# A change to a kernel

A Trainium2 kernel in raw Bass. Each change is traced through the code before it is run; then its result is given, and at the end why.

## The inputs

From the reference program:

~~~python
D_MODEL = 1024
BATCH = 1
SEQ = 512
DEPTH = 2
DEC_BATCH = 1
DEC_SEQ = 32
PAST_LEN = 128
CHUNK = 64
N_EVEN = (DEPTH + 1) // 2
N_ODD = DEPTH // 2
EPS = 1e-6
NEG_INF = -1e30
A_WIDTH = D_MODEL // 2
A_CONV = 3
B_HEADS = 8
B_KV_HEADS = 2
B_HEAD_DIM = 64
IDX_HEADS = 8
IDX_DIM = 32
TOPK_MAX = 256
Q_BLOCK = 128
REL_BUCKETS = 32
REL_MAX_DIST = 128
RNN_WIDTH = D_MODEL
RNN_BLOCKS = 8
RNN_BLOCK = RNN_WIDTH // RNN_BLOCKS
C_CONV = 4
RG_C = 8.0
MEM_LEN = 256
X_HEADS = 4
X_HEAD_DIM = D_MODEL // X_HEADS
D_FF = 2816
F_CONV = 3
EVEN_SIZES = (A_WIDTH, A_WIDTH, A_WIDTH, B_HEADS * B_HEAD_DIM, B_KV_HEADS * B_HEAD_DIM,
              B_KV_HEADS * B_HEAD_DIM, IDX_HEADS * IDX_DIM, IDX_DIM, IDX_HEADS)
EVEN_IN = 3 * A_WIDTH + B_HEADS * B_HEAD_DIM + 2 * B_KV_HEADS * B_HEAD_DIM + IDX_HEADS * IDX_DIM + IDX_DIM + IDX_HEADS
EVEN_OUT = A_WIDTH + B_HEADS * B_HEAD_DIM
kernel_name = "hybrid_streaming_conv_dsa_rglru_step"
~~~

The reference program's inputs, by name, type and shape:

~~~text
x_prompt: float32 [1, 512, 1024]
x_sample: float32 [1, 32, 1024]
cache_b_k: float32 [1, 1, 128, 2, 64]
cache_b_v: float32 [1, 1, 128, 2, 64]
cache_b_kidx: float32 [1, 1, 128, 32]
state_a_conv: float32 [1, 1, 2, 512]
state_c_conv: float32 [1, 1, 3, 1024]
state_c_h: float32 [1, 1, 1024]
state_ffn_conv: float32 [2, 1, 2, 2816]
cache_mem_k: float32 [2, 1, 256, 4, 256]
cache_mem_v: float32 [2, 1, 256, 4, 256]
mem_prompt: float32 [1, 256, 1024]
rel_table: float32 [32, 8]
g_mix: float32 [2, 1024]
w_in_even: float32 [1, 1024, 2600]
a_conv_w: float32 [1, 3, 512]
b_q_norm: float32 [1, 64]
b_k_norm: float32 [1, 64]
w_out_even: float32 [1, 1024, 1024]
w_in_odd: float32 [1, 1024, 2048]
c_conv_w: float32 [1, 4, 1024]
c_conv_b: float32 [1, 1024]
c_w_a: float32 [1, 8, 128, 128]
c_b_a: float32 [1, 1024]
c_w_i: float32 [1, 8, 128, 128]
c_b_i: float32 [1, 1024]
c_lambda: float32 [1, 1024]
w_out_odd: float32 [1, 1024, 1024]
g_mem: float32 [2, 1024]
g_x: float32 [2, 1024]
w_xq: float32 [2, 1024, 1024]
w_xk: float32 [2, 1024, 1024]
w_xv: float32 [2, 1024, 1024]
x_q_norm: float32 [2, 256]
x_k_norm: float32 [2, 256]
w_xo: float32 [2, 1024, 1024]
g_ffn: float32 [2, 1024]
w_up: float32 [2, 1024, 5632]
f_conv_w: float32 [2, 3, 2816]
f_conv_b: float32 [2, 2816]
w_down: float32 [2, 2816, 1024]
~~~

## The kernel

This version passes the check below. Parts that the changes do not touch are left out, as marked.

~~~python
import math
from contextlib import ExitStack
import numpy as np
import concourse.bass as bass
from concourse import mybir
P = 128
PROMPT, GAP, SAMPLE = 512, 4, 32
SS = PROMPT
T = SS + SAMPLE
H = T // 2
GS = PROMPT + GAP
TG = GS + SAMPLE
HP = PROMPT // 2
D, KT = 1024, 8
PAST = 128
DEPTH = 2
HEADS, HD, IDX_HEADS, IDX_DIM = 8, 64, 8, 32
XHEADS, MEM = 4, 256
FF_T, HALF_T = 22, 11
# ... lines 20 to 58 left out
C0, T0, COLS = {}, {}, []
_c = _t = 0
for _name, _n, _cols in PHASES:
    C0[_name], T0[_name] = _c, _t
# ... lines 63 to 65 left out
N_CHUNKS, N_EVICTS = _c, _t
# ... lines 67 to 72 left out
def parts(c, cols, halved=False):
# ... lines 74 to 78 left out
BIAS_OFF = {0: 384, 1: 256, 2: 128, 3: 0, 4: 256}
IDX_GROUPS = [(j, half) for j in TOPK_TILES for half in range(2)]
TOPK_ROUNDS = [(j, r) for j in TOPK_TILES for r in range(QTILES[j][4])]
UNITS = [(j, n, t) for j in range(4) for t in range(4) for n in range(2)] + [(4, n, None) for n in range(2)]
PAIRS = len(UNITS) // 2
# ... lines 84 to 91 stand in the diff
THIRD_SLOTS = {2, *(T0[_p] + 2 for _p in ("xq0", "up0a", "xq1", "up1a"))}
FOURTH_SLOTS = {3: 0, T0["up0a"] + 3: 2, T0["up1a"] + 3: 5}
PAR_FIRST = PAR["bq"][0]
XUNITS = [0, 1, 2, 4, 3]
VALUES_AT = [0, 1, 3, 2, 4]
# ... lines 97 to 112 left out
def build(nc, a, o, scratch, bands):
    ctx = ExitStack()
    with ctx:
        def at(name, shape, dt, offset):
            return nc.alloc_sbuf_tensor_at(name, shape, dt, offset=offset)
# ... lines 118 to 122 left out
        def pack(start, limit, items):
            out = []
            for name, shape, dt in items:
                out.append(at(name, shape, dt, start))
                start += size(shape, dt)
            assert start <= limit, (items[0][0], start, limit)
            return out
        tile_b = size([P, T], F32)
        X_AT = 16512
        XHL_AT = X_AT + KT * T * 4
        HHL_AT = XHL_AT + 2 * KT * T * 4
        HALF_B = size([P, HALF_T, T], F32)
        W_AT = HHL_AT + 2 * HALF_B
        C_AT = W_AT + 6 * CHUNK_MAX * 4
        END = 229344
        X = at("X", [P, KT, T], F32, X_AT)
        XH, XL = pack(XHL_AT, HHL_AT, [("XH", [P, KT, T], F32R), ("XL", [P, KT, T], F32R)])
        HH, HL = pack(HHL_AT, W_AT, [("HH", [P, HALF_T, T], F32R), ("HL", [P, HALF_T, T], F32R)])
# ... lines 141 to 149 left out
        M_AT = C_AT + sum(size(s, d) for _, s, d in consts)
        RSTD, PR, CST, CQ, CSTB, RM, RMC, SP, NSP, SPT, HB, GQ, FST, AST, CSTATE, HST, STAT, WARM = pack(C_AT, M_AT, consts)
        IDENT, ONES_D, ONES_X, ONES_B = (CST[:, 128 * i:128 * i + 128] for i in range(4))
        SPREAD, SPREAD_K, MEAN_Q, MEAN_K = CQ[:, 0:128], CQ[:, 128:256], CQ[:, 256:288], CQ[:, 288:320]
        S_AT = M_AT + 4 * 8192
        MK, MV, CK, CV = pack(M_AT, S_AT, [("MK", [P, 8, MEM], F32), ("MV", [P, 2, D], F32), ("CK", [P, 8, MEM], F32),
                                           ("CV", [P, 2, D], F32)])
        MRAW = at("MRAW", [P, 8, MEM], F32, M_AT)
        SQ, SQA, STD = pack(S_AT, END, [("SQ", [P, 2, T], F32), ("SQA", [P, T], F32), ("STD", [P, T], F32)])
        S2 = S_AT + size([P, 2, T], F32) + 2 * tile_b
# ... lines 160 to 163 left out
        EB = at("EB", [P, 8, 512], F32, M_AT + 2 * 8192)
        BT, OH, RT, MSQ = pack(M_AT + 2 * 8192, S_AT, [("BT", [8, 640], F32), ("OH", [32, 640], F32),
                                                       ("RT", [32, 8], F32), ("MSQ", [P, 8, MEM], F32)])
        EBS = at("EBS", [P, 2, PAST + SAMPLE], F32, XHL_AT + 32768)
# ... lines 168 to 171 left out
        QSQ = at("QSQ", [P, 4, T], F32, HHL_AT + HALF_B)
        KSQ, KSA, KST, KRC = pack(HTAIL, HHL_AT + HALF_B, [("KSQ", [P, 2, MEM], F32), ("KSA", [P, 2, MEM], F32),
                                                           ("KST", [P, MEM], F32), ("KRC", [P, MEM], F32)])
        KWB = at("KWB", [P, T], F32, HTAIL + 2208)
        PTS = at("PTS", [P, 2, 2, 4, 4, P], F32, XHL_AT)
        MH = [at("MH0", [P, 8, MEM], F32R, HHL_AT + A_TILES * T * 4), at("MH1", [P, 8, MEM], F32R, M_AT + 2 * 8192)]
# ... lines 178 to 184 stand in the diff
            (f"RA{m}", [P, T], F32) for m in range(3)])
        RA = [ra[:] for ra in RA] + [at(f"RA{3 + 3 * i}", [P, 3, T], F32, (HTAIL, LTAIL)[i])[:, n, :] for i in range(2) for n in range(3)]
# ... lines 187 to 192 stand in the diff
        AX = nc.alloc_psum_tensor("AX", [P, 4, 512], F32)
        PSB = PS[:].rearrange("p s h n -> p (s h) n")
        def score_bank(s, h):
            return PS[:, s % 2, h, :] if s else AX[:, 2 + h, :]
        def query_mean_at(u):
            return 2 if u % 4 == 3 else 0
        def cross_out(s):
# ... lines 200 to 206 stand in the diff
            return tiles[:, 0:8, SS:T].rearrange("p (h d) q -> p d h q", d=2)
        def banks(t, slot):
            if isinstance(t, int) and t in THIRD_SLOTS:
                return AX[:, 2:4, :]
            if isinstance(t, int) and t in FOURTH_SLOTS:
                return AX[:, 0:2, :]
            return PS[:, slot, :, :]
        def sem(name):
            return ctx.enter_context(nc.semaphore(name))
        raw_landed = [sem("raw_landed0"), sem("raw_landed1")]
        hi_done, lo_done, chunk_done, evicted = sem("hi_done"), sem("lo_done"), sem("chunk_done"), sem("evicted")
        cq_landed = sem("cq_landed")
        par_landed, cst_landed, bias_in_landed = sem("par_landed"), sem("cst_landed"), sem("bias_in_landed")
        x_landed = [sem(f"x_landed{i}") for i in range(KT // 2)]
        mem_landed, kv_landed, cache_landed, out_stored = sem("mem_landed"), sem("kv_landed"), sem("cache_landed"), sem("out_stored")
        band_out, band_in, sample_band_in = sem("band_out"), sem("band_in"), sem("sample_band_in")
        v_step = sem("v_step")
        xh_ready, xl_ready, sq_ready, sq_summed = sem("xh_ready"), sem("xl_ready"), sem("sq_ready"), sem("sq_summed")
        warm_in, warm_out, par_rest_landed = sem("warm_in"), sem("warm_out"), sem("par_rest_landed")
        ssq_done, std_ready, std_read = sem("ssq_done"), sem("std_ready"), sem("std_read")
        q_sq, q_mm, q_std, q_spread, q_out = sem("q_sq"), sem("q_mm"), sem("q_std"), sem("q_spread"), sem("q_out")
        value_out = sem("value_out")
        mk_sq, mk_sum, mk_mm, mk_std, mk_read, mk_out = (sem("mk_sq"), sem("mk_sum"), sem("mk_mm"), sem("mk_std"),
                                                         sem("mk_read"), sem("mk_out"))
        hn_sq, hn_sum, hn_mm, hn_std, hn_out = sem("hn_sq"), sem("hn_sum"), sem("hn_mm"), sem("hn_std"), sem("hn_out")
        msq_ready, msum_ready, mssq_mm, mstd_ready = sem("msq_ready"), sem("msum_ready"), sem("mssq_mm"), sem("mstd_ready")
        rmt_done, rmc_ready, mh_ready, ml_ready = sem("rmt_done"), sem("rmc_ready"), sem("mh_ready"), sem("ml_ready")
        band_mm, band_vec, ki_ready, wt_done, wq_ready = sem("band_mm"), sem("band_vec"), sem("ki_ready"), sem("wt_done"), sem("wq_ready")
        vt_mm, vt_ready, idx_mm, relu_done, idx_sum = sem("vt_mm"), sem("vt_ready"), sem("idx_mm"), sem("relu_done"), sem("idx_sum")
        r2_ready, yc_tap = sem("r2_ready"), sem("yc_tap")
        mb_ready, yc_ready, yh_even, yl_even = sem("mb_ready"), sem("yc_ready"), sem("yh_even"), sem("yl_even")
        qk_done, lg_ready, exp_done, p_ready = sem("qk_done"), sem("lg_ready"), sem("exp_done"), sem("p_ready")
# ... lines 239 to 245 stand in the diff
        rxh, rxl, gates_read = sem("rxh"), sem("rxl"), sem("gates_read")
        ig_used, decay_ready, root_ready, scanned, last_kept = sem("ig_used"), sem("decay_ready"), sem("root_ready"), sem("scanned"), sem("last_kept")
        gelu2, ry, ryh, ryl = sem("gelu2"), sem("ry"), sem("ryh"), sem("ryl")
        k1_sq, k1_sum, k1_mm, k1_std, k1_out = sem("k1_sq"), sem("k1_sum"), sem("k1_mm"), sem("k1_std"), sem("k1_out")
        def par(name, i=0, n=1):
            if isinstance(i, int):
                return PR[:, PAR[name][0] + i:PAR[name][0] + i + n]
            return PR[:, bass.ds(i + PAR[name][0], n)]
# ... lines 254 to 264 left out
        def _(sp):
            def load(c, src, cols, parity):
                if not isinstance(c, int) or c >= 2:
                    sp.wait_ge(lo_done, c * 2 - 2)
                sp.dma_start(WRAW[parity][:, 0:cols], src).then_inc(raw_landed[parity], 16)
            def stream(ph, first=0, last=None):
                c0 = C0[ph] + first
                with sp.Fori(0, ((LEN[ph] if last is None else last) - first) // 2) as i:
                    for k in range(2):
                        load(i * 2 + (c0 + k), a["w_" + ph][i * 2 + (first + k)], COLS[c0 + k], (c0 + k) % 2)
            def store(dst, src):
                sp.dma_start(dst, src).then_inc(out_stored, 16)
                return 1
# ... lines 278 to 290 left out
            sp.dma_start(KTT[:, PROMPT:PROMPT + PAST], a["cache_k"]).then_inc(kv_landed, 16)
            for g in range(4):
                sp.dma_start(KI[32 * g:32 * g + 32, PROMPT:PROMPT + PAST], a["cache_ki"]).then_inc(kv_landed, 16)
# ... lines 294 to 315 left out
            sp.wait_ge(chunk_done, C0["mv0"])
# ... lines 317 to 324 left out
            for l in range(DEPTH):
                if l == 1:
                    for i, cols in enumerate(ODD_COLS):
                        c = C0["odd"] + i
                        kind, m = ODD_WORK[i]
                        src = a["w_mv1"][m] if kind == "value" else a["w_odd"][ODD.index((kind, m)), :, 0:cols]
                        load(c, src, cols, c % 2)
# ... lines 332 to 348 stand in the diff
                for half in "ab":
                    stream(f"up{l}{half}")
                    stream(f"down{l}{half}")
                sp.wait_ge(gb_ready, FF_T * (l + 1))
                n += store(o["f_state"][l], FST[:])
                sp.wait_ge(out_stored, 16 * n)
# ... lines 355 to 360 stand in the diff
            def lo(c, cols, parity, halved=False):
                cuts = parts(None, cols, halved)
                for n, first, last in cuts:
# ... lines 364 to 373 stand in the diff
                    n += 1
                if n == 0:
                    lo(c, COLS[c], c % 2, halved)
                    c += 1
                    continue
# ... lines 379 to 384 left out
        def _(act):
            def hi(c, parity, cols, turn):
                act.wait_ge(raw_landed[parity], turn * 16 + 16)
                if not isinstance(c, int) or c >= 2:
                    act.wait_ge(chunk_done, c - 1)
                cuts = parts(c if isinstance(c, int) else None, cols)
                for _, first, last in cuts:
                    act.activation(WHI[parity][:, first:last], WRAW[parity][:, first:last],
                                   ACT.Copy).then_inc(hi_done, 2 // len(cuts))
            def ahead(c):
                if c + 2 < N_CHUNKS:
                    hi(c + 2, c % 2, COLS[c + 2], (c + 2) // 2)
            def norm_tile(norm, m, k):
# ... lines 398 to 400 left out
                act.activation(XH[:, m, :], X[:, m, :], ACT.Copy, scale=par(g, m + g0)).then_inc(xh_ready, 1)
                act.activation(SQ[:, k, :], X[:, m, :], ACT.Square).then_inc(sq_ready, 1)
            def std_free(use):
                at_ = STD_USES.index(use)
                if at_:
                    act.wait_ge(std_read, at_)
            def std(norm):
                act.wait_ge(ssq_done, norm + 1)
                std_free(("n", norm))
                act.activation(halves(STD[:]), AX[:, 0:2, 0:H], ACT.Sqrt, bias=par("eps")).then_inc(std_ready, 1)
            def head_square(u, src, ready):
                act.wait_ge(evicted, ready)
                if u:
                    act.wait_ge(hn_mm, u)
                act.activation(SQ[:], src, ACT.Square).then_inc(hn_sq, 1)
            def head_std(u):
                act.wait_ge(hn_mm, u + 1)
                std_free(("h", u))
                at_ = query_mean_at(u)
                act.activation(halves(STD[:]), AX[:, at_:at_ + 2, 0:H], ACT.Sqrt, bias=par("eps")).then_inc(hn_std, 1)
# ... lines 421 to 536 left out
            def evict_pt(u):
# ... lines 538 to 543 left out
                if j < 4:
                    src = AX[:, u % 2, 0:kb * P].rearrange("p (k q) -> p k q", q=P)
                    act.activation(PTS[:, j % 2, n, 0:kb, t, :], src, ACT.Copy).then_inc(pt_read, 1)
# ... lines 547 to 551 left out
            def evict_o(j):
# ... lines 553 to 555 left out
                act.activation(HH[:, 4:8, q0:q0 + nq], src, ACT.Copy).then_inc(yh_even, 1)
            for p in range(PAIRS + 4):
# ... lines 558 to 561 left out
                for u in (2 * p, 2 * p + 1):
                    if 2 <= p < PAIRS + 2:
                        evict_pt(u - 4)
                    if p < PAIRS:
# ... lines 566 to 568 left out
                        act.activation(logits(u)[:, 0:nk], logits(u)[:, 0:nk], ACT.Exp, scale=-1.0,
                                       bias=STAT[:, 0, u:u + 1], accum_out=STAT[:, 1, u:u + 1]).then_inc(exp_done, 1)
            for m in range(LEN["out_even"]):
# ... lines 572 to 574 left out
                if m < XHEADS:
                    key_square(m)
                if 1 <= m < XHEADS + 1:
                    key_std(m - 1)
            def cross(l):
                c0, u0, t0 = C0[f"xq{l}"], HN0[f"xq{l}"], T0[f"xq{l}"]
# ... lines 581 to 616 stand in the diff
                    if u < 4:
                        act.activation(HH[:, 2 * u:2 * u + 2, 0:PROMPT], cross_out(s), ACT.Copy).then_inc(xyh, 1)
                    else:
# ... lines 620 to 641 stand in the diff
                ph = f"up{l}{half}"
                c0, t0, f0 = C0[ph], T0[ph], HALF_T * "ab".index(half)
                q0 = FF_T * l + f0
                def tile(f, between, first=False):
                    act.wait_ge(gb_ready, f + (q0 + 1))
                    act.activation(YB[:], GB[:, 4:4 + TG], ACT.Identity, scale=par("f_w", f * 3 + (3 * q0 + 2)),
                                   bias=par("f_b", f + q0)).then_inc(gconv0, 1)
# ... lines 649 to 655 left out
                    act.activation(HH[:, f, :], H32[:], ACT.Copy).then_inc(hh_ready, 1)
# ... lines 657 to 665 left out
            def softplus():
                act.activation(SP[:], par("lam", 0, 8), ACT.Abs).then_inc(lam_a, 1)
                act.wait_ge(lam_a, 1)
                act.activation(SP[:], SP[:], ACT.Exp, scale=-1.0).then_inc(lam_a, 1)
            def odd_layer():
                c0, t0 = C0["odd"], T0["odd"]
                def first_tap(m):
                    act.wait_ge(evicted, t0 + ODD.index(("conv", m)) + 1)
                    act.activation(TB[:], RCV[:, 4:4 + TG], ACT.Identity, scale=par("c_w", 4 * m + 3),
                                   bias=par("c_b", m)).then_inc(rconv0, 1)
                    act.wait_ge(rconv0, 2 * m + 1)
                    act.activation(RCV[:, GS + 1:GS + 4], par("c_hist", 4 * m, 3), ACT.Copy).then_inc(rconv0, 1)
                def conv_high(m):
                    act.wait_ge(rx_ready, m + 1)
                    act.activation(HH[:, m, :], RB[:, m, :], ACT.Copy).then_inc(rxh, 1)
                def gate_tanh(m):
                    act.wait_ge(chunk_done, ODD_C[next(item for item in GATES_BEHIND if GATES_BEHIND[item] == m)] + 1)
                    act.activation(halves(RA[m]), AX[:, 0:2, 0:H], ACT.Tanh, scale=0.5,
                                   bias=HB[:, m:m + 1]).then_inc(gates_read, 1)
                    if m:
                        act.wait_ge(ig_used, m)
                    act.activation(halves(RIG), AX[:, 2:4, 0:H], ACT.Tanh, scale=0.5,
                                   bias=HB[:, 8 + m:9 + m]).then_inc(gates_read, 1)
# ... lines 689 to 709 left out
                def memory_values(ch):
                    act.wait_ge(chunk_done, MVC[1][4 * ch + 3] + 1)
                    for mb in range(2):
                        ins = act.activation(MV[:, mb, 512 * ch:512 * ch + 512], AX[:, 2 + mb, :], ACT.Copy,
                                             scale=RMC[:, mb:mb + 1])
# ... lines 715 to 790 left out
        def _(pe):
# ... lines 792 to 796 left out
            def chunk(c, parity, t, slot, kt, rh, rl, ready=None, base=0, skip=0, halfway=None, behind=None,
# ... lines 798 to 824 left out
                ins.then_inc(chunk_done, 1)
# ... lines 826 to 837 left out
            def mean_square(norm):
                pe.wait_ge(sq_summed, 8 * norm + 8)
                if HN_BEFORE[norm]:
                    pe.wait_ge(hn_std, HN_BEFORE[norm])
# ... lines 842 to 847 stand in the diff
                    pe.wait_ge(hn_std, u)
                at_ = query_mean_at(u)
                if at_:
                    pe.wait_ge(xexp, 4 + 20 * (u // 4))
                for i in range(2):
                    ins = pe.matmul(AX[:, at_ + i, 0:H], ONES_X, SQA[:, i * H:(i + 1) * H], start=True, stop=True)
                ins.then_inc(hn_mm, 1)
# ... lines 855 to 912 left out
            def query_means():
# ... lines 914 to 916 left out
                for i in range(2):
                    cols = slice(i * H, i * H + H)
# ... lines 919 to 1027 left out
            def memory_mean(hd):
# ... lines 1029 to 1031 left out
                pe.matmul(AX[:, hd % 2, 0:MEM], ONES_X, KSA[:, hd % 2, :], start=True, stop=True).then_inc(mk_mm, 1)
# ... lines 1033 to 1037 left out
            def cross(l):
                c0, t0, u0 = C0[f"xq{l}"], T0[f"xq{l}"], HN0[f"xq{l}"]
                norm = READS[f"xq{l}"]
                b = 5 * l
                def scores(s):
                    u = XUNITS[s]
                    if s == 0 and l:
                        pe.wait_ge(xyl, b)
                    if s in (1, 2):
# ... lines 1047 to 1061 stand in the diff
                    ins.then_inc(xs_done, 1)
                def turn(s):
                    px = (PX0, PX1)[s % 2]
# ... lines 1065 to 1070 stand in the diff
                        for mb in range(2):
                            if XUNITS[s] < 4:
                                ins = pe.transpose(AX[:, mb, P * i:P * i + P], px[:, i, P * mb:P * mb + P], IDENT)
# ... lines 1074 to 1104 stand in the diff
                    if first == 0:
                        pe.wait_ge(lo_done, c * 2 + 2)
                        pe.wait_ge(evicted, t - 1)
                    for k in range(first, last):
# ... lines 1109 to 1114 left out
                    if last == KT:
                        ins.then_inc(chunk_done, 1)
                for m in range(8):
                    chunk(c0 + m, (c0 + m) % 2, t0 + m, (t0 + m) % 2, KT, XH, XL, xl_ready if m == 0 else None, 8 * norm)
                    if m == 0:
                        mean_square(norm)
                    if m in (2, 4, 6):
                        head_mean(u0 + m // 2 - 1)
# ... lines 1123 to 1139 stand in the diff
                values(2)
                out_part(0, 0, 4)
                values(4)
                out_part(0, 4, 6)
# ... lines 1144 to 1147 left out
            def odd_layer():
# ... lines 1149 to 1158 left out
                def key_mean(p):
# ... lines 1160 to 1162 left out
                    pe.matmul(odd_key_mean(p), ONES_X, SQA[:, 0:512], start=True, stop=True).then_inc(k1_mm, 1)
# ... lines 1164 to 1195 left out
        def _(dve):
            steps = Steps()
            def link(ins):
                ins.then_inc(v_step, 1)
                dve.wait_ge(v_step, steps.next())
# ... lines 1201 to 1232 left out
            def head_rstd(u, cols):
                dve.wait_ge(hn_std, u + 1)
                dve.reciprocal(SQA[:, 0:cols], STD[:, 0:cols]).then_inc(std_read, 1)
                dve.wait_ge(std_read, STD_USES.index(("h", u)) + 1)
# ... lines 1237 to 1301 left out
            for u in range(5):
# ... lines 1303 to 1306 left out
                if u == 0:
                    dve.wait_ge(wt_done, 1)
                    scale = float(IDX_HEADS * IDX_DIM) ** -0.5
# ... lines 1310 to 1417 left out
            for p in range(PAIRS + 4):
                if p in (3, VALUE_TURNS):
                    memory_values(int(p > 3))
                for u in (2 * p, 2 * p + 1):
                    if u < len(UNITS):
                        j, n, t = UNITS[u]
                        nk, b0 = QTILES[j][3], BIAS_OFF[j]
                        bias = EB[:, 4 * n + t, b0:b0 + nk] if j < 4 else EBS[:, n, :]
# ... lines 1426 to 1433 left out
                if p in TILE_END:
# ... lines 1435 to 1438 left out
                    dve.tensor_tensor(HL[:, 4:8, q0:q0 + nq], src, HHf[:, 4:8, q0:q0 + nq], ALU.subtract).then_inc(yl_even, 1)
# ... lines 1440 to 1448 left out
            def residual(ph, behind=None):
                c0, t0, norm = C0[ph], T0[ph], FEEDS.get(ph)
                def tile(m, k):
                    dve.wait_ge(chunk_done, m + (c0 + 1))
                    dve.tensor_tensor(halves(X[:, m, :]), PS[:, (t0 + k) % 2, :, 0:H], halves(X[:, m, :]), ALU.add).then_inc(evicted, 1)
# ... lines 1454 to 1468 left out
            for m in range(LEN["out_even"]):
                dve.wait_ge(chunk_done, C0["out_even"] + m + 1)
# ... lines 1471 to 1474 left out
                if m < XHEADS:
                    key_sum(m)
                if 2 <= m < XHEADS + 2:
                    key_head(m - 2)
# ... lines 1479 to 1484 stand in the diff
                                                       SQA[:], ALU.mult, ALU.mult)
                    ins.then_inc(hn_out, 1)
# ... lines 1487 to 1492 stand in the diff
                    dve.wait_ge(xexp, 4 * (b + s) + 4)
                    if XUNITS[s] == 4:
                        link(dve.reciprocal(STAT[:, 3, 4 * s:4 * s + 1], STAT[:, 3, 4 * s:4 * s + 1]))
                        dve.tensor_scalar(px[:, 0, :], px[:, 0, :], STAT[:, 3, 4 * s:4 * s + 1], None, ALU.mult).then_inc(xp, 1)
# ... lines 1497 to 1499 left out
                    dve.tensor_tensor(px[0:nq, :, :], px[0:nq, :, :], rs.unsqueeze(2).to_broadcast([nq, 4, MEM]),
                                      ALU.mult).then_inc(xp, 1)
                def maximum(s):
                    nq = P if XUNITS[s] < 4 else SAMPLE
                    dve.wait_ge(xs_done, b + s + 1)
# ... lines 1505 to 1516 stand in the diff
                    if u < 4:
                        dve.tensor_tensor(HL[:, 2 * u:2 * u + 2, 0:PROMPT], cross_out(s), HHf[:, 2 * u:2 * u + 2, 0:PROMPT],
                                          ALU.subtract).then_inc(xyl, 1)
                    else:
                        dve.tensor_tensor(sample_tiles(HL), by_part(cross_out(s)), sample_tiles(HHf),
                                          ALU.subtract).then_inc(xyl, 1)
                for hd in range(XHEADS):
                    evict(c0 + 2 * hd, t0 + 2 * hd, (t0 + 2 * hd) % 2, QX[:, 2 * hd, :])
# ... lines 1525 to 1551 stand in the diff
                ph = f"up{l}{half}"
                c0, t0, f0 = C0[ph], T0[ph], HALF_T * "ab".index(half)
                q0 = FF_T * l + f0
                if half == "a":
                    link(dve.memset(GB[:, 0:4], 0.0))
                    link(dve.memset(GB[:, GS + 4 - GAP:GS + 4], 0.0))
                    rstd(READS[ph])
                def pair(f):
# ... lines 1560 to 1571 left out
                    dve.wait_ge(chunk_done, f * 2 + (c0 + 2))
                    dve.tensor_tensor(halves(H32[:]), banks(f * 2 + (t0 + 1), (t0 + 1) % 2)[:, :, 0:H], halves(H32[:]), ALU.mult).then_inc(evicted, 1)
                    dve.wait_ge(hh_ready, f + (q0 + 1))
                    dve.tensor_tensor(HL[:, f, :], H32[:], HHf[:, f, :], ALU.subtract).then_inc(hl_ready, 1)
# ... lines 1576 to 1767 left out
def kernel(**inputs):
# ... lines 1769 to 1783 left out
    def cols(v):
# ... lines 1785 to 1823 left out
    odd = _chunks(f["w_in_odd"][0], KT)
# ... lines 1825 to 1835 left out
    ins = {k: nc.dram_tensor(f"in_{k}", v.shape, mybir.dt.from_np(v.dtype), kind="ExternalInput").ap()
           for k, v in arrays.items()}
# ... lines 1838 to 1860 left out
~~~

## The check

Each version is built for the chip and then run in the instruction-level simulator with its race detector on. The run must end, and the outputs must be finite and agree with the reference within bounds. A version can fail by a data race, a semaphore race, a deadlock, NaN or inf, wrong values, a read of memory that it has not written, or a refusal by the build. The simulator fills memory that was never written with NaN and refuses most reads of bytes that still belong to an earlier tile.

## Change 1, to the kernel above

~~~diff
--- before.py
+++ after.py
@@ -84,8 +84,8 @@
 KEY_STORES = 5
 VALUE_TURNS = 7
 TILE_END = {8: 0, 11: 1, 15: 2, 19: 3, 20: 4}
-STD_USES = [("n", 0), ("m", 0), ("q", 0), ("n", 1)] + [("h", u) for u in range(4)] + [
-    ("n", 2), ("n", 3), ("k", 0), ("n", 4)] + [("h", u) for u in range(4, 8)] + [("n", 5)]
+STD_USES = [("n", 0), ("m", 0), ("q", 0), ("n", 1)] + [("h", u) for u in range(3)] + [
+    ("n", 2), ("n", 3), ("k", 0), ("n", 4)] + [("h", u) for u in range(4, 7)] + [("n", 5)]
 HN0 = {"xq0": 0, "xq1": 4}
 READS = {"in_even": 0, "xq0": 1, "up0a": 2, "odd": 3, "xq1": 4, "up1a": 5}
 FEEDS = {"out_even": 1, "xo0": 2, "down0b": 3, "out_odd": 4, "xo1": 5}
@@ -178,7 +178,11 @@
         ML = [at("ML0", [P, 8, MEM], F32R, HHL_AT + HALF_B + A_TILES * T * 4), at("ML1", [P, 8, MEM], F32R, M_AT + 3 * 8192)]
         QX = at("QX", [P, 8, T], F32, S2)
         PX0, PX1 = at("PX0", [P, 4, MEM], F32, HTAIL), at("PX1", [P, 4, MEM], F32, LTAIL)
-        PTX = at("PTX", [P, 3, 2, 512], F32, XHL_AT)
+        PTXH, PTXL, PTXS, ROWS = pack(XHL_AT, HHL_AT, [("PTXH", [P, 3, 2, 512], F32R), ("PTXL", [P, 3, 2, 512], F32R),
+                                                       ("PTXS", [P, 256], F32), ("ROWS", [P, 256], F32)])
+        MKH, MKL = at("MKH", [P, 8, MEM], F32R, S2 + KT * T * 4), at("MKL", [P, 8, MEM], F32R, M_AT)
+        QLOW = at("QLOW", [P, 8, T], F32R, S2)
+        HHL = at("HHL", [P, 2, HALF_T, T], F32R, HHL_AT)
         GB, YB, GE, H32 = pack(S2, END, [("GB", [P, 4 + TG], F32), ("YB", [P, TG], F32), ("GE", [P, TG], F32),
                                          ("H32", [P, T], F32)])
         RB, RCV, *RA = pack(S2, END, [("RB", [P, 8, T], F32), ("RCV", [P, 4 + TG], F32)] + [
@@ -187,6 +191,7 @@
         RIG = RA.pop()
         TB = at("TB", [P, TG], F32, S_AT + 2 * MEM * 4)
         RU, RG = at("RU", [P, 8, T], F32, HHL_AT), at("RG", [P, 8, T], F32, HHL_AT + HALF_B)
+        PTXHf, MKHf, HHLf = PTXH[:].bitcast(F32), MKH[:].bitcast(F32), HHL[:].bitcast(F32)
         XHf, HHf, MHf = XH[:].bitcast(F32), HH[:].bitcast(F32), [m[:].bitcast(F32) for m in MH]
         WHIf = [w[:].bitcast(F32) for w in WHI]
         PS = nc.alloc_psum_tensor("PS", [P, 2, 2, 512], F32)
@@ -200,7 +205,15 @@
             if XUNITS[s] == 4:
                 return PS[:, 1, 1, 256:512]
             return AX[:, 2:4, :]
-        SAMPLE_ROWS, SAMPLE_ROWS_OUT = PS[:, 1, 1, 0:256], PTX[:, XUNITS.index(4) % 3, 1, 0:256]
+        SAMPLE_ROWS = PS[:, 1, 1, 0:256]
+        TURN_AT = {0: 0, 1: 1, 2: 2, 4: 0}
+        TURNS_SPLIT = {0: 0, 1: 1, 2: 2, 3: 3, 4: 3}
+        def query_high(tiles, u):
+            return tiles[:, :, 2 * u + 1, 0:PROMPT]
+        def value_split(tiles, pair):
+            return tiles[:, 4 * pair:4 * pair + 4:2, 0:2 * MEM].rearrange("p u (k n) -> p u k n", k=2)
+        def value_pair(pair):
+            return MV[:, :, 512 * pair:512 * pair + 512].rearrange("p k (u n) -> p u k n", u=2)
         def by_part(ap):
             return ap.rearrange("p (d h q) -> p d h q", d=2, h=XHEADS)
         def sample_tiles(tiles):
@@ -239,7 +252,10 @@
         pt_done, pt_read, pv_done = sem("pt_done"), sem("pt_read"), sem("pv_done")
         xs_done, xnm, xexp, xp, xt_done = sem("xs_done"), sem("xnm"), sem("xexp"), sem("xp"), sem("xt_done")
         xt_read, xpv_done, xyh, xyl = sem("xt_read"), sem("xpv_done"), sem("xyh"), sem("xyl")
-        xrow_done, xrow_read = sem("xrow_done"), sem("xrow_read")
+        xrow_done, xrow_read, xt_low = sem("xrow_done"), sem("xrow_read"), sem("xt_low")
+        keys_stored, key_high, key_low = sem("keys_stored"), sem("key_high"), sem("key_low")
+        value_high, value_low = sem("value_high"), sem("value_low")
+        query_rounded, query_rest, query_gained = sem("query_rounded"), sem("query_rest"), sem("query_gained")
         gb_ready, gconv0, gconv, gelu_done = sem("gb_ready"), sem("gconv0"), sem("gconv"), sem("gelu_done")
         hh_ready, hl_ready = sem("hh_ready"), sem("hl_ready")
         lam_a, lam_v, rconv0, rx_ready = sem("lam_a"), sem("lam_v"), sem("rconv0"), sem("rx_ready")
@@ -332,17 +348,19 @@
                     stream("out_odd")
                     n += store(o["c_state"], CSTATE[:])
                     n += store(o["h_last"], HST[:])
-                stream(f"xq{l}")
+                stream(f"xq{l}", 0, 2)
+                sp.wait_ge(*((mk_out, 4) if l == 0 else (k1_out, 2)))
+                sp.dma_start(o["mem_k"][l], MK[:]).then_inc(keys_stored, 16)
+                stream(f"xq{l}", 2)
                 sp.wait_ge(*((yl_even, A_TILES + 5) if l == 0 else (chunk_done, C0["out_odd"])))
                 sp.dma_start(CK[:], a["cache_mk"][l]).then_inc(cache_landed, 16)
                 sp.dma_start(CV[:], a["cache_mv"][l]).then_inc(cache_landed, 16)
-                sp.wait_ge(*((mk_out, 4) if l == 0 else (k1_out, 2)))
-                n += store(o["mem_k"][l], MK[:])
                 sp.wait_ge(*((evicted, T0["mv0"] + 2) if l == 0 else (value_out, 2)))
                 n += store(o["mem_v"][l], MV[:])
                 stream(f"xo{l}")
                 if l == 0:
                     sp.wait_ge(out_stored, 16 * n)
+                    sp.wait_ge(keys_stored, 16)
                     sp.wait_ge(xs_done, 5)
                     sp.wait_ge(xpv_done, 5)
                     sp.dma_start(MRAW[:], a["mem"]).then_inc(mem_landed, 16)
@@ -355,6 +373,7 @@
             for m in range(KT):
                 sp.wait_ge(evicted, T0["down1b"] + m + 1)
                 n += store(o["y"][:, m, :], X[:, m, :])
+            sp.wait_ge(keys_stored, 16 * DEPTH)
             sp.wait_ge(out_stored, 16 * n)
         @block.gpsimd
         def _(pool):
@@ -364,10 +383,38 @@
                     pool.wait_ge(hi_done, c * 2 + n)
                     pool.tensor_tensor(WLO[parity][:, first:last], WRAW[parity][:, first:last], WHIf[parity][:, first:last],
                                        ALU.subtract).then_inc(lo_done, 2 // len(cuts))
+            def keys_rest(l, pair):
+                if pair == 0:
+                    pool.wait_ge(keys_stored, 16 * l + 16)
+                pool.wait_ge(key_high, 2 * l + pair + 1)
+                pool.tensor_tensor(MKL[:, 4 * pair:4 * pair + 4, :], MK[:, 4 * pair:4 * pair + 4, :],
+                                   MKHf[:, 4 * pair:4 * pair + 4, :], ALU.subtract).then_inc(key_low, 1)
+            def values_rest(l, pair):
+                pool.wait_ge(value_high, 2 * l + pair + 1)
+                pool.tensor_tensor(value_split(HL, pair), value_pair(pair), value_split(HHf, pair),
+                                   ALU.subtract).then_inc(value_low, 1)
+            def queries_rest(l, u):
+                pool.wait_ge(query_rounded, 4 * l + u + 1)
+                pool.tensor_tensor(QLOW[:, 2 * u:2 * u + 2, 0:PROMPT], QX[:, 2 * u:2 * u + 2, 0:PROMPT], query_high(HHLf, u),
+                                   ALU.subtract).then_inc(query_rest, 1)
+            def cross(l):
+                c0 = C0[f"xq{l}"]
+                for m in range(8):
+                    lo(c0 + m, COLS[c0 + m], (c0 + m) % 2)
+                    if m in (2, 3):
+                        keys_rest(l, m - 2)
+                    if m in (3, 4):
+                        values_rest(l, m - 3)
+                    if m in (5, 7):
+                        queries_rest(l, (m - 5) // 2)
             c = 0
             while c < N_CHUNKS:
+                if c in (C0["xq0"], C0["xq1"]):
+                    cross(int(c == C0["xq1"]))
+                    c += 8
+                    continue
                 halved = c in IN_HALVES
-                stop = min(x for x in (C0["odd"], C0["out_odd"], N_CHUNKS) if x > c)
+                stop = min(x for x in (C0["xq0"], C0["odd"], C0["out_odd"], C0["xq1"], N_CHUNKS) if x > c)
                 pair, n = COLS[c:c + 2], 0
                 while c + 2 * n + 2 <= stop and COLS[c + 2 * n:c + 2 * n + 2] == pair and all(
                         (c + 2 * n + k in IN_HALVES) == halved for k in range(2)):
@@ -581,36 +628,62 @@
                 ahead(c0)
                 std(READS[f"xq{l}"])
                 b = 5 * l
+                for pair in range(2):
+                    if pair == 0:
+                        act.wait_ge(*((mk_out, 4) if l == 0 else (k1_out, 2)))
+                    act.activation(MKH[:, 4 * pair:4 * pair + 4, :], MK[:, 4 * pair:4 * pair + 4, :],
+                                   ACT.Copy).then_inc(key_high, 1)
+                for pair in range(2):
+                    act.wait_ge(chunk_done, c0)
+                    act.activation(value_split(HH, pair), value_pair(pair), ACT.Copy).then_inc(value_high, 1)
+                def query_round(u):
+                    act.wait_ge(hn_out, u0 + u + 1)
+                    act.activation(query_high(HHL, u), QX[:, 2 * u:2 * u + 2, 0:PROMPT], ACT.Copy).then_inc(query_rounded, 1)
+                def query_gain():
+                    act.wait_ge(hn_sq, u0 + 4)
+                    for d in range(2):
+                        ins = act.activation(QX[:, 6 + d, SS:T], QX[:, 6 + d, SS:T], ACT.Copy, scale=par("xq", 2 * l + d))
+                    ins.then_inc(query_gained, 1)
+                def query_round_last():
+                    for d in range(2):
+                        ins = act.activation(HHL[:, d, 7, 0:PROMPT], QX[:, 6 + d, 0:PROMPT], ACT.Copy,
+                                             scale=par("xq", 2 * l + d))
+                    ins.then_inc(query_rounded, 1)
+                def query_root():
+                    act.wait_ge(hn_mm, u0 + 4)
+                    act.activation(STAT[:, 0, 0:4], AX[:, 2, 0:4], ACT.Sqrt, bias=par("eps"))
+                    act.activation(STAT[96:128, 0, 4:5], AX[96:128, 2, 4:5], ACT.Sqrt, bias=par("eps")[96:128, :]).then_inc(hn_std, 1)
                 def exponentials(s):
                     nq, px = (P if XUNITS[s] < 4 else SAMPLE), (PX0, PX1)[s % 2]
                     act.wait_ge(xnm, b + s + 1)
                     if s >= 2:
                         act.wait_ge(xt_done, b + s - 1)
                     if XUNITS[s] == 4:
-                        act.activation(px[:, 0, :], score_bank(s, 0)[:, 0:MEM], ACT.Exp, scale=1.0 / 16,
+                        act.activation(px[:, 0, :], score_bank(s, 0)[:, 0:MEM], ACT.Exp, scale=STAT[:, 1, 4:5],
                                        bias=STAT[:, 2, 4 * s:4 * s + 1], accum_out=STAT[:, 3, 4 * s:4 * s + 1]).then_inc(xexp, 4)
                         return
                     for i in range(4):
                         act.activation(px[0:nq, i, :], score_bank(s, i // 2)[0:nq, 256 * (i % 2):256 * (i % 2) + 256],
-                                       ACT.Exp, scale=1.0 / 16, bias=STAT[0:nq, 2, 4 * s + i:4 * s + i + 1],
+                                       ACT.Exp, scale=STAT[:, 1, i:i + 1] if XUNITS[s] == 3 else 1.0 / 16,
+                                       bias=STAT[0:nq, 2, 4 * s + i:4 * s + i + 1],
                                        accum_out=STAT[0:nq, 3, 4 * s + i:4 * s + i + 1]).then_inc(xexp, 1)
-                for hd in range(XHEADS):
-                    if hd < XHEADS - 1:
-                        ahead(c0 + 2 * hd + 1)
+                for hd in range(XHEADS - 1):
+                    ahead(c0 + 2 * hd + 1)
                     head_square(u0 + hd, QX[:, 2 * hd:2 * hd + 2, :], t0 + 2 * hd + 2)
+                    if hd:
+                        query_round(hd - 1)
                     if hd == 2:
                         exponentials(0)
-                    if hd < XHEADS - 1:
-                        ahead(c0 + 2 * hd + 2)
-                        head_std(u0 + hd)
+                    ahead(c0 + 2 * hd + 2)
+                    head_std(u0 + hd)
                 def turned(s):
                     act.wait_ge(xt_done, b + s + 1)
-                    if s >= 3:
-                        act.wait_ge(xpv_done, b + s - 2)
                     if XUNITS[s] < 4:
-                        act.activation(PTX[:, s % 3, :, :], AX[:, 0:2, :], ACT.Copy).then_inc(xt_read, 1)
+                        if s == 4:
+                            act.wait_ge(xpv_done, b + 1)
+                        act.activation(PTXH[:, TURN_AT[s], :, :], AX[:, 0:2, :], ACT.Copy).then_inc(xt_read, 1)
                     else:
-                        act.activation(PTX[:, s % 3, 0, 0:256], AX[:, 0, 0:256], ACT.Copy).then_inc(xt_read, 1)
+                        act.activation(PTXS[:], AX[:, 0, 0:256], ACT.Copy).then_inc(xt_read, 1)
                 def high_part(s):
                     u = XUNITS[s]
                     act.wait_ge(xpv_done, b + VALUES_AT.index(s) + 1)
@@ -620,22 +693,26 @@
                         act.activation(sample_tiles(HH), by_part(cross_out(s)), ACT.Copy).then_inc(xyh, 1)
                 def sample_rows():
                     act.wait_ge(xrow_done, l + 1)
-                    act.activation(SAMPLE_ROWS_OUT, SAMPLE_ROWS, ACT.Copy).then_inc(xrow_read, 1)
-                head_std(u0 + XHEADS - 1)
+                    act.activation(ROWS[:], SAMPLE_ROWS, ACT.Copy).then_inc(xrow_read, 1)
+                query_round(2)
+                head_square(u0 + 3, QX[:, 6:8, :], t0 + 8)
+                query_gain()
+                turned(0)
+                query_round_last()
+                query_root()
                 exponentials(1)
-                turned(0)
                 exponentials(2)
+                high_part(0)
                 turned(1)
-                high_part(0)
+                ahead(c0 + 7)
                 exponentials(3)
                 turned(2)
                 exponentials(4)
                 turned(3)
                 high_part(1)
                 sample_rows()
+                high_part(3)
                 turned(4)
-                high_part(3)
-                ahead(c0 + 7)
                 high_part(2)
                 high_part(4)
             def ffn_up(l, half):
@@ -842,6 +919,13 @@
                 for i in range(2):
                     ins = pe.matmul(AX[:, i, 0:H], ONES_D, SQA[:, i * H:(i + 1) * H], start=True, stop=True)
                 ins.then_inc(ssq_done, 1)
+            def query_mean(l):
+                u = HN0[f"xq{l}"] + 3
+                pe.wait_ge(hn_sum, u + 1)
+                pe.wait_ge(xexp, 4 + 20 * l)
+                for i in range(4):
+                    pe.matmul(AX[:, 2, i:i + 1], SQA[:, P * i:P * i + P], ONES_X[:, 0:1], start=True, stop=True)
+                pe.matmul(AX[96:128, 2, 4:5], SQA[:, SS:T], ONES_X[:, 0:1], start=True, stop=True).then_inc(hn_mm, 1)
             def head_mean(u):
                 pe.wait_ge(hn_sum, u + 1)
                 if u:
@@ -1047,15 +1131,21 @@
                         pe.wait_ge(evicted, t0 + 6 + s)
                     if s >= 3:
                         pe.wait_ge(xexp, 4 * (b + s) - 4)
-                    pe.wait_ge(hn_out, u0 + min(u, 3) + 1)
-                    if u == 4:
+                    if u < 4:
+                        pe.wait_ge(query_rest, 4 * l + u + 1)
+                        pe.wait_ge(key_low, 2 * l + u // 2 + 1)
+                    else:
+                        pe.wait_ge(hn_out, u0 + 3)
+                        pe.wait_ge(query_gained, l + 1)
                         pe.wait_ge(cache_landed, 32 * (l + 1))
                     for i in range(4):
                         bank, cols = score_bank(s, i // 2), slice(256 * (i % 2), 256 * (i % 2) + 256)
                         for d in range(2):
                             if u < 4:
-                                ins = pe.matmul(bank[:, cols], QX[:, 2 * u + d, P * i:P * i + P], MK[:, 2 * u + d, :],
-                                                start=d == 0, stop=d == 1)
+                                high, low = HHL[:, d, 2 * u + 1, P * i:P * i + P], QLOW[:, 2 * u + d, P * i:P * i + P]
+                                pe.matmul(bank[:, cols], high, MKH[:, 2 * u + d, :], start=d == 0, stop=False)
+                                pe.matmul(bank[:, cols], high, MKL[:, 2 * u + d, :], start=False, stop=False)
+                                ins = pe.matmul(bank[:, cols], low, MKH[:, 2 * u + d, :], start=False, stop=d == 1)
                             else:
                                 ins = pe.matmul(score_bank(s, 0)[32 * i:32 * i + 32, 0:MEM], QX[:, 2 * i + d, SS:T],
                                                 CK[:, 2 * i + d, :], start=d == 0, stop=d == 1)
@@ -1065,6 +1155,7 @@
                     pe.wait_ge(xp, b + s + 1)
                     if s:
                         pe.wait_ge(xt_read, b + s)
+                        pe.wait_ge(xt_low, 4 * l + TURNS_SPLIT[s])
                     else:
                         pe.wait_ge(hn_std, u0 + 3)
                     for i in range(4 if XUNITS[s] < 4 else 1):
@@ -1074,31 +1165,35 @@
                             else:
                                 ins = pe.transpose(AX[:, 0, P * mb:P * mb + P], px[:, 0, P * mb:P * mb + P], IDENT)
                     ins.then_inc(xt_done, 1)
-                def values(s, halves_of=(0, 1)):
+                def values(s):
                     u = XUNITS[s]
                     pe.wait_ge(xt_read, b + s + 1)
                     if s or l:
                         pe.wait_ge(xyl, b + LOW_BEFORE[s])
                     if s == 0:
                         pe.wait_ge(hn_std, u0 + 4)
-                    for d in halves_of:
-                        for mb in range(2):
-                            ins = pe.matmul(cross_out(s)[:, d, :], MV[:, mb, P * (2 * u + d):P * (2 * u + d) + P],
-                                            PTX[:, s % 3, mb, :], start=mb == 0, stop=mb == 1)
-                    if halves_of[-1] == 1:
-                        ins.then_inc(xpv_done, 1)
+                    pe.wait_ge(value_low, 2 * l + u // 2 + 1)
+                    for d in range(2):
+                        for n, (value, turned) in enumerate(((HH, PTXH), (HL, PTXH), (HH, PTXL))):
+                            if n == 2 and d == 0:
+                                pe.wait_ge(xt_low, 4 * l + TURNS_SPLIT[s] + 1)
+                            for mb in range(2):
+                                at_ = MEM * mb + P * d
+                                ins = pe.matmul(cross_out(s)[:, d, :], value[:, 2 * u, at_:at_ + P], turned[:, TURN_AT[s], mb, :],
+                                                start=n == 0 and mb == 0, stop=n == 2 and mb == 1)
+                    ins.then_inc(xpv_done, 1)
                 def sample_values(s):
                     pe.wait_ge(xt_read, b + s + 1)
                     for mb in range(2):
                         for i in range(XHEADS):
                             at_ = P * mb + 32 * i
-                            ins = pe.matmul(SAMPLE_ROWS[32 * i:32 * i + 32, :], PTX[:, s % 3, 0, at_:at_ + 32],
+                            ins = pe.matmul(SAMPLE_ROWS[32 * i:32 * i + 32, :], PTXS[:, at_:at_ + 32],
                                             CV[:, mb, 256 * i:256 * i + 256], start=mb == 0, stop=mb == 1)
                     ins.then_inc(xrow_done, 1)
                 def sample_turn(s):
                     pe.wait_ge(xrow_read, l + 1)
                     for d in range(2):
-                        ins = pe.transpose(cross_out(s)[:, P * d:P * d + P], SAMPLE_ROWS_OUT[:, P * d:P * d + P], IDENT)
+                        ins = pe.transpose(cross_out(s)[:, P * d:P * d + P], ROWS[:, P * d:P * d + P], IDENT)
                     ins.then_inc(xpv_done, 1)
                 def out_part(m, first, last):
                     c, t = C0[f"xo{l}"] + m, T0[f"xo{l}"] + m
@@ -1123,17 +1218,16 @@
                     if m == 5:
                         scores(0)
                 scores(1)
-                head_mean(u0 + 3)
                 turn(0)
+                query_mean(l)
                 scores(2)
                 values(0)
+                scores(3)
                 turn(1)
-                scores(3)
                 scores(4)
                 turn(2)
-                values(1, (0,))
+                values(1)
                 turn(3)
-                values(1, (1,))
                 sample_values(3)
                 turn(4)
                 sample_turn(3)
@@ -1479,6 +1573,7 @@
             def cross(l):
                 c0, t0, u0 = C0[f"xq{l}"], T0[f"xq{l}"], HN0[f"xq{l}"]
                 rstd(READS[f"xq{l}"])
+                dve.memset(STAT[:, 0, 4:5], 1.0)
                 def query_scale(hd):
                     for d in range(2):
                         ins = dve.scalar_tensor_tensor(QX[:, 2 * hd + d, :], QX[:, 2 * hd + d, :], par("xq", 2 * l + d),
@@ -1487,6 +1582,25 @@
                 def query_head(hd):
                     head_rstd(u0 + hd, T)
                     query_scale(hd)
+                def query_rest_of(u):
+                    dve.wait_ge(query_rounded, 4 * l + u + 1)
+                    if u < 3:
+                        dve.tensor_tensor(QLOW[:, 2 * u:2 * u + 2, 0:PROMPT], QX[:, 2 * u:2 * u + 2, 0:PROMPT],
+                                          query_high(HHLf, u), ALU.subtract).then_inc(query_rest, 1)
+                        return
+                    for d in range(2):
+                        ins = dve.scalar_tensor_tensor(QLOW[:, 6 + d, 0:PROMPT], QX[:, 6 + d, 0:PROMPT], par("xq", 2 * l + d),
+                                                       HHLf[:, d, 7, 0:PROMPT], ALU.mult, ALU.subtract)
+                    ins.then_inc(query_rest, 1)
+                def query_factors():
+                    dve.wait_ge(hn_std, u0 + 4)
+                    link(dve.reciprocal(STAT[:, 1, 0:5], STAT[:, 0, 0:5]))
+                    dve.tensor_scalar(STAT[:, 1, 0:5], STAT[:, 1, 0:5], 1.0 / 16, None, ALU.mult).then_inc(hn_out, 1)
+                    dve.wait_ge(hn_out, u0 + 4)
+                def turned_low(s):
+                    dve.wait_ge(xt_read, b + s + 1)
+                    dve.tensor_tensor(PTXL[:, TURN_AT[s], :, :], AX[:, 0:2, :], PTXHf[:, TURN_AT[s], :, :],
+                                      ALU.subtract).then_inc(xt_low, 1)
                 b = 5 * l
                 def normalise(s):
                     nq, px = (P if XUNITS[s] < 4 else SAMPLE), (PX0, PX1)[s % 2]
@@ -1505,12 +1619,15 @@
                     if XUNITS[s] == 4:
                         nm = STAT[:, 2, 4 * s:4 * s + 1]
                         link(dve.tensor_reduce(nm, score_bank(s, 0)[:, 0:MEM], AXX, ALU.max, negate=True))
-                        dve.tensor_scalar(nm, nm, 1.0 / 16, None, ALU.mult).then_inc(xnm, 1)
+                        dve.tensor_scalar(nm, nm, STAT[:, 1, 4:5], None, ALU.mult).then_inc(xnm, 1)
                         return
                     src = (PS[0:nq, s % 2, :, :] if s else AX[0:nq, 2:4, :]).rearrange("p h (i n) -> p (h i) n", i=2)
                     nm = STAT[0:nq, 2, 4 * s:4 * s + 4]
                     link(dve.tensor_reduce(nm, src, AXX, ALU.max, negate=True))
-                    dve.tensor_scalar(nm, nm, 1.0 / 16, None, ALU.mult).then_inc(xnm, 1)
+                    if XUNITS[s] == 3:
+                        dve.tensor_tensor(nm, nm, STAT[:, 1, 0:4], ALU.mult).then_inc(xnm, 1)
+                    else:
+                        dve.tensor_scalar(nm, nm, 1.0 / 16, None, ALU.mult).then_inc(xnm, 1)
                 def low_part(s):
                     u = XUNITS[s]
                     dve.wait_ge(xyh, b + VALUES_AT.index(s) + 1)
@@ -1525,27 +1642,32 @@
                     if hd == 3:
                         normalise(0)
                         head_rstd(u0 + 2, T)
+                        query_scale(2)
                     elif hd:
                         query_head(hd - 1)
                     evict(c0 + 2 * hd + 1, t0 + 2 * hd + 1, (t0 + 1) % 2, QX[:, 2 * hd + 1, :])
                     if hd == 3:
-                        query_scale(2)
+                        query_rest_of(2)
                     head_sum(u0 + hd, T)
                     if hd == 2:
                         maximum(0)
                 maximum(1)
-                head_rstd(u0 + 3, T)
+                turned_low(0)
+                query_rest_of(3)
+                maximum(2)
+                query_factors()
                 normalise(1)
-                query_scale(3)
-                maximum(2)
                 normalise(2)
+                low_part(0)
+                turned_low(1)
                 maximum(3)
-                low_part(0)
+                maximum(4)
                 normalise(3)
-                maximum(4)
+                turned_low(2)
                 normalise(4)
                 low_part(1)
                 low_part(3)
+                turned_low(4)
                 low_part(2)
                 low_part(4)
             def ffn_up(l, half):
~~~

### Trace

1. The hunks, in the diff's order.
- `STD_USES` drops ("h", 3) and ("h", 7).
- New SBUF views are PTXH, PTXL, PTXS and ROWS at XHL_AT; MKH behind QX; MKL over MK; QLOW over QX; HHL over HH and HL.
- New helpers are `TURN_AT`, `TURNS_SPLIT`, `query_high`, `value_split` and `value_pair`.
- New semaphores are xt_low, keys_stored, key_high/low, value_high/low, query_rounded, query_rest and query_gained.
- SP moves the mem_k store between xq chunks 1 and 2.
- Pool gets its own `cross(l)` with three kinds of subtraction.
- ACT rounds keys, values and queries, takes the last head's root into STAT, and reorders its turns.
- PE gets `query_mean`, three-product scores and values, and a new order.
- DVE gets a STAT memset, `query_rest_of`, `query_factors`, `turned_low` and a new order.

2. Does the space hold? PTXH and PTXL take 12288 bytes each, and PTXS and ROWS 1024 each: 26624 of the 34816 bytes of XH and XL. MKH ends at S2 + 17408 + 8192 = S2 + 25600. The existing pack from S2 holds RB 17408, RCV 2208 and three RA of 2176, together 26144, and is asserted against END. Both fit.

3. Can the in-place subtractions damage a value still needed? MKL replaces MK. `keys_rest` pair 0 waits `keys_stored, 16 * l + 16`, so the DRAM copy has left, and `key_high` shows that ACT has read that pair. Pair 1 waits its own key_high. QLOW replaces columns 0:512 only, and the sample scores read QX columns `SS:T`. Each element is read and rewritten at the same address. This closes.

4. Do the tiles of HH and HL collide? Values use even tiles 2u, with the high part in HH and the low part in HL. Rounded queries use tile 2u+1 of both. `values` reads `value[:, 2 * u, at_:at_ + P]` with at_ = 256*mb + 128*d, which matches MV column 256*u + 128*d. `high_part` overwrites tiles 2u and 2u+1 only after xpv_done for that unit, and the PE completes matmuls in program order, so that unit's scores are finished too. The first rounding into HH waits `chunk_done, c0`, which ends the output projection's reads. It holds.

5. Turned probabilities: slots are s=0→0, 1→1, 2→2, 4→0. `turned(4)` waits `xpv_done, b + 1`, the end of values(0). xt_low is incremented by DVE alone in the order 0, 1, 2, 4. The waits in `values` are 1, 2, 3, 4 (plus 4l), and turn(3) and turn(4) wait 3. AX banks 0:2 are read by ACT, then by DVE after xt_read. The counts agree.

6. Last head: `query_mean` writes AX bank 2 after `xexp, 4 + 20 * l`, the end of exponentials(0). Its output columns 0..3 cover 128 queries each, and partitions 96:128 of column 4 take the 32 sample queries of head 3, where score rows 32i with i = 3 lie. The memset to 1.0 leaves 1/16 for the other heads. hn_mm, hn_std and hn_out still reach u0 + 4. values(0) waits `hn_std, u0 + 4` before it reuses bank 2. That is consistent.

7. Is there a cycle? Layer 0, ACT: query_round(2), turned(0), query_root, exponentials(1), exponentials(2), high_part(0). PE: turn(0), query_mean, scores(2), values(0), scores(3), turn(1). DVE: maximum(1), turned_low(0), query_rest_of(3), maximum(2), query_factors, normalise(1). scores(3) needs exponentials(1), whose maximum and root are ready. scores(4) needs exponentials(2), whose xnm comes from maximum(2). turn(3) needs turned_low(2) after normalise(3), which needs exponentials(3), behind `ahead(c0 + 7)`. That load needs only lo_done for chunk c0+7. No cycle shows.

8. Who increments query_rest? Pool does for units 0 and 1, at m = 5 and m = 7 of its `cross`. DVE does for units 2 and 3, in `query_rest_of`. PE waits `query_rest, 4 * l + u + 1`: 1, 2, 3, 4 in layer 0. Are these four increments ordered?
For unit 0: DVE's unit 2 needs query_round(2), which ACT issues after exponentials(0), which needs scores(0), which needs count 1. Count 1 can be met by Pool unit 0 alone, since Pool is ahead of its own unit 1.

9. For unit 1: scores(1) waits count 2. Pool issues `lo(c0 + 7, ...)` and only then `queries_rest(l, 1)`. DVE's `query_rest_of(2)` stands after the evict of tile 7. That evict needs chunk c0+7, hence lo_done for that chunk, but lo_done is incremented by the instruction before the Pool subtraction.
Its other wait is `query_rounded, 4 * l + u + 1` = 3. ACT's query_round(2) waits `hn_out, u0 + 3`, from DVE's query_scale(2). Neither needs Pool unit 1.

10. Does anything else tie them? ACT's ahead(c0+6) rounds chunk c0+8 and needs raw_landed. SP's load of c0+8 waits `lo_done, c * 2 - 2`, which means chunk c0+6 is done. ahead(c0+7), for c0+9, comes after query_round(2). The PE's waits in scores(1) are key_low 2l+1 (pair 0), the evictions and query_rest. None follows Pool's unit 1 subtraction.
So with Pool unit 1 still running, the sum may reach 2 from Pool unit 0 and DVE unit 2.

11. Consequence: scores(1) may pass its wait and read QLOW tiles 2 and 3 while Pool writes them. The wait for 3 in scores(2) has the same doubt, because DVE unit 3 may stand in for Pool unit 1: it needs only turned_low(0), behind scores(1). In plain timing the Pool subtraction of 1024 elements probably ends while chunk 7's matmuls still run, so the values themselves would tend to be right. A detector that goes by order rather than time sees a wait that different increments can meet.

12. Remaining places: STD_USES matches the three head_rstd calls per layer. MKH's old tenants in the odd layer end before `std`, behind chunk c0. The whole store of MRAW waits `keys_stored, 16`. The final wait is 32. MV written by ACT in layer 1 and read again by ACT rests on left-out waits.

13. Weighing: layout, counts and order otherwise hold. The one opening is query_rest, shared by Pool and DVE with no order between Pool unit 1 and DVE unit 2. The semaphore is met before the data it guards, so the forecast is a semaphore race, with a data race on QLOW as its companion.

Verdict before the run: it fails with a semaphore race (chance of passing: 27 in 100).

### Result

The version failed with a semaphore race.

~~~text
SemaphoreRace: DVE (I-12403) increments semaphore 198:query_rest from 2 to 3 and is not ordered after PE (I-6046)'s wait for it >= 2, which can be met by Pool (I-1111) (incremented it to 2) and also by this update: on hardware the wait may pass after either.
~~~

## Trying a fix

Steps 8 to 10 found it. Pool I-1111 brings `query_rest` to 2, PE I-6046 is the wait for 2 in layer 0's `scores(1)`, and DVE I-12403 is the unit 2 subtraction. DVE must wait for both Pool counts before adding its own; one wait does that for both layers.

~~~diff
--- before.py
+++ after.py
@@ -1648,4 +1648,5 @@
                     evict(c0 + 2 * hd + 1, t0 + 2 * hd + 1, (t0 + 1) % 2, QX[:, 2 * hd + 1, :])
                     if hd == 3:
+                        dve.wait_ge(query_rest, 4 * l + 2)
                         query_rest_of(2)
                     head_sum(u0 + hd, T)
~~~

DVE's third and fourth increments now follow both Pool increments, so PE's waits for 1 and 2 can be met by Pool alone. In layer 1 the new wait is for 6, after the four of layer 0. No cycle appears: Pool unit 1 needs `query_rounded` from ACT's `query_round(1)` and chunk c0+7, both issued before `exponentials(0)`. The remaining risk is a second fault that the first hid, in the new tenants of SBUF or the STAT values, whose neighbours partly stand in left-out lines. Chance of passing: 75 in 100.

The patched version passed the check.

The pass confirms that with the added wait the detector finds no other fault; the patched version was not run on a chip. The patch cures the fault: PE's waits for 1 and 2 now need Pool's own counts. It gives up one overlap: DVE's subtraction for unit 2, and its work behind that, wait for Pool's unit 1, whose data they do not read. "DVE must wait for both Pool counts" is too strong: PE could count each engine apart.

## Why change 1 failed

The rule for these waits, where each increment is of 1: an increment that the wait did not count must be ordered after the wait, or after the increments that it counted. Before the change PE waited `hn_out, u0 + min(u, 3) + 1`, and in these heads DVE raised that semaphore in its own order.

By the code a chip can be harmed: scores(1) could read `QLOW` tiles 2 and 3 before Pool finishes writing them. It takes a late Pool; not run.

The trace in hindsight. The forecast was right. Steps 8 to 10 decided it by splitting the four increments between Pool and DVE and finding nothing behind Pool's unit 1.

Step 11 is false in "it needs only turned_low(0)": `query_rest_of(3)` also waits `query_rounded, 4 * l + u + 1`, which is 4 in layer 0. Its doubt about scores(2) costs no data: Pool gives at most 2 of the 3, so DVE unit 2 has finished.

Step 7 is false in "needs only lo_done": the rounding of chunk c0+9 also waits `chunk_done, c - 1`, which is c0+8, and its load stands behind SP's cache and `mem_v` waits.

Step 12's "store of MRAW" is a load.

Step 11's timing is a guess. Steps 9 and 12 lean on left-out lines, namely `evict` and the older tenants. The result settles the unit 1 doubt. The patched version keeps the shared semaphore but puts Pool's counts before DVE's, so the count of 3 in scores(2) now covers Pool's unit 1 as well.

To carry over. When part of a job moves to a second engine and both increment one semaphore, check for every count awaited whether the other engine's next increment can arrive first. If nothing orders it after the wait, or after the increments that the wait counts, the count need not name the data it guards.
